# A change to a kernel

A Trainium2 kernel in Tile for eight cores. Each change is traced through the code before it is run; then its result is given, and at the end why.

## The inputs

From the reference program:

~~~python
D_MODEL = 1024
BATCH = 1
SEQ = 1024
DEPTH = 1
GRID_W = 64
MEM_LEN = 256
BRANCH_W = D_MODEL // 2
N_BRANCH = 3
DN_HEADS = 4
DN_HEAD_DIM = BRANCH_W // DN_HEADS
DN_CHUNK = 64
CONV_W = 5
CONV_PAD = CONV_W // 2
ATT_HEADS = 8
ATT_KV_HEADS = 2
ATT_GROUP = ATT_HEADS // ATT_KV_HEADS
ATT_HEAD_DIM = BRANCH_W // ATT_HEADS
ROPE_AXIS_DIM = ATT_HEAD_DIM // 2
ROPE_PAIRS = ROPE_AXIS_DIM // 2
ROPE_THETA = 10000.0
Q_BLOCK = 128
X_HEADS = 4
X_HEAD_DIM = BRANCH_W // X_HEADS
D_FF = 4 * D_MODEL
EPS = 1e-6
DN_QKV_COLS = 3 * BRANCH_W
DN_Z_COLS = BRANCH_W
DN_BETA_COLS = 2 * DN_HEADS
DN_ALPHA_COLS = 2 * DN_HEADS
ATT_Q_COLS = ATT_HEADS * ATT_HEAD_DIM
ATT_KV_COLS = ATT_KV_HEADS * ATT_HEAD_DIM
X_Q_COLS = X_HEADS * X_HEAD_DIM
GATE_COLS = N_BRANCH * D_MODEL
IN_SPLITS = (DN_QKV_COLS, DN_Z_COLS, DN_BETA_COLS, DN_ALPHA_COLS, ATT_Q_COLS, ATT_KV_COLS, ATT_KV_COLS, X_Q_COLS, GATE_COLS)
IN_COLS = sum(IN_SPLITS)
~~~

## The kernel

This version passes the check below.

~~~python
import numpy as np
import ml_dtypes
import concourse.bass as bass
from concourse import mybir
from concourse.libnrt import PhysicalAddress, get_dma_mask_from_physical, logical_to_physical_core_id
F32 = mybir.dt.float32
BF = mybir.dt.bfloat16
ACT = mybir.ActivationFunctionType
ALU = mybir.AluOpType
AX = mybir.AxisListType
GROUPS = [list(range(8))]
EPS = 1e-6
def input_shard_spec():
    return {}
def _tables():
    bf = ml_dtypes.bfloat16
    p = np.arange(128)
    eye = np.eye(128, dtype=np.float32)
    rev = eye[::-1].copy()
    le = (p[:, None] <= p[None, :]).astype(np.float32)
    gt = (p[:, None] > p[None, :]).astype(np.float32)
    ones = np.ones((128, 128), np.float32)
    neg = np.where(p[None, :] < p[:, None], -30000.0, 0.0).astype(np.float32)
    masks = []
    b = 1
    while b < 128:
        m = (((p[:, None] // b) % 2 == 1) & (p[None, :] // b == p[:, None] // b - 1)).astype(np.float32)
        masks.append(m)
        b *= 2
    cb = np.concatenate([eye, rev, ones, le, gt, np.tile(neg, (1, 4))] + masks, axis=1).astype(bf)
    cf = np.concatenate([le, gt, ones, eye], axis=1).astype(np.float32)
    inv = 10000.0 ** (-np.arange(16, dtype=np.float64) / 16)
    rope = np.zeros((2, 128, 2, 8, 64), np.float32)
    for d in range(2):
        t = np.arange(1024) if d == 0 else 1023 - np.arange(1024)
        ang = np.stack([(t // 64)[:, None] * inv, (t % 64)[:, None] * inv], 1)
        c, s = np.cos(ang), np.sin(ang)
        cc = np.stack([c, c], 2).reshape(1024, 64)
        ss = np.stack([s, -s], 2).reshape(1024, 64)
        rope[d, :, 0] = cc.reshape(8, 128, 64).transpose(1, 0, 2)
        rope[d, :, 1] = ss.reshape(8, 128, 64).transpose(1, 0, 2)
    perm = np.stack([eye, rev]).astype(bf)
    z = np.zeros_like(eye)
    xsel = np.stack([np.concatenate([eye, z], 1), np.concatenate([z, rev], 1)]).astype(bf)
    flag = np.array([[0.0], [1.0]], np.float32)
    return cb, cf, rope.reshape(2, 128, 1024), perm, xsel, flag
def blk(j):
    return slice(j * 128, (j + 1) * 128)
def flat(ap):
    return ap.rearrange("p a b -> p (a b)")
def tri(ap, a):
    return ap.rearrange("p (a b) -> p a b", a=a)
def kernel(tc, ins, outs):
    nc = tc.nc
    out = outs[0]
    x, mem, w_in = ins["x"], ins["mem"], ins["w_in"]
    cb_d, cf_d, rope_d, perm_d, xsel_d, flag_d = [nc.inline_tensor(t, name=n) for t, n in zip(_tables(), ["tcb", "tcf", "trope", "tperm", "txsel", "tflag"])]
    pid = nc.partition_id()
    dr = pid % 2
    hd = pid // 2
    left, right = "left", "right"
    def pool(name, side, **kw):
        with tc.using_default_side(side):
            cm = tc.sbuf_pool(name=name, **kw)
            return cm, cm.__enter__()
    cst_cm, cst = pool("cst", left, bufs=1)
    wst_cm, wst = pool("wst", left, bufs=5)
    p1w_cm, p1w = pool("p1w", right, bufs=1)
    wA, wB, wC = [p1w.tile([128, 4, 1024], BF, tag=t, bufs=1, name=t) for t in ("wA", "wB", "wC")]
    p1b_cm, p1b = pool("p1b", right, bufs=1)
    p1a_cm, p1a = pool("p1a", left, bufs=1)
    ps_cm = tc.psum_pool(name="ps", bufs=1)
    ps = ps_cm.__enter__()
    def PM(nm, dt=F32):
        return ps.tile([128, 512 if dt == F32 else 1024], dt, tag="mm", bufs=4, name=nm)
    def PF(nm, dt=F32):
        return ps.tile([128, 512 if dt == F32 else 1024], dt, tag="fl", bufs=4, name=nm)
    mm = nc.tensor.matmul
    tp = nc.tensor.transpose
    tt = nc.vector.tensor_tensor
    stt = nc.vector.scalar_tensor_tensor
    ts = nc.vector.tensor_scalar
    act = nc.scalar.activation
    gtt = nc.gpsimd.tensor_tensor
    def row8(ap):
        return ap.unsqueeze(1).to_broadcast([128, 8, 128])
    def col(ap, n=8, m=128):
        return ap.unsqueeze(2).to_broadcast([128, n, m])
    one1 = cst.tile([1, 2], F32, name="one1")
    nc.vector.memset(one1[:], 1.0)
    act(one1[:, 1:2], one1[:, 0:1], ACT.Sqrt)
    perm = cst.tile([128, 128], BF, name="perm")
    nc.sync.dma_start(out=perm[:], in_=perm_d[bass.ds(dr, 1), :, :].rearrange("o p f -> p (o f)"))
    cb = cst.tile([128, 2048], BF, name="cb")
    ident, revI, ones_b = cb[:, 0:128], cb[:, 128:256], cb[:, 256:384]
    ULb, UGb = cb[:, 384:512], cb[:, 512:640]
    neg4 = cb[:, 640:1152]
    def lmask(l):
        return cb[:, 1152 + 128 * l:1280 + 128 * l]
    qr = p1a.tile([128, 16, 64], BF, name="qr")
    dgr = p1a.tile([128, 2, 5, 128], BF, tag="f4", bufs=5, name="dgr")
    ksq = p1a.tile([128, 2, 512], BF, tag="sq", bufs=2, name="ksq")
    wqkv = [p1a.tile([128, 8, 128], BF, name="wqkv%d" % i) for i in range(3)]
    pc = p1a.tile([128, 3, 516], BF, name="pc")
    diag = p1a.tile([128, 3, 5, 128], BF, name="diag")
    xT = p1a.tile([128, 8, 1024], BF, name="xT")
    R = p1a.tile([128, 514], F32, name="R")
    wxq = p1a.tile([128, 8, 128], BF, name="wxq")
    rows = p1a.tile([39, 128], BF, name="rows")
    for i, nm in enumerate(("mix_norm_w", "mem_norm_w", "ffn_norm_w")):
        nc.scalar.dma_start(out=rows[8 * i:8 * i + 8, :], in_=ins[nm][0, :].rearrange("(k p) -> k p", p=128))
    for i in range(3):
        nc.gpsimd.dma_start(out=rows[24 + 5 * i:29 + 5 * i, :], in_=ins["dn_conv_w"][0, :, bass.ds(hd * 128 + 512 * i, 128)])
    scb = cst.tile([128, 2], BF, name="scb")
    scal = cst.tile([128, 4], F32, name="scal")
    nc.scalar.dma_start(out=scb[:, 0:1], in_=ins["dn_a_log"][0, bass.ds(dr, 1), bass.ds(hd, 1)].to_broadcast([128, 1]))
    nc.scalar.dma_start(out=scb[:, 1:2], in_=ins["dn_dt_bias"][0, bass.ds(dr, 1), bass.ds(hd, 1)].to_broadcast([128, 1]))
    nc.scalar.dma_start(out=scal[:, 0:1], in_=flag_d[bass.ds(dr, 1), :].to_broadcast([128, 1]))
    qkw = cst.tile([128, 2, 64], F32, name="qkw")
    nc.gpsimd.dma_start(out=qkw[:, 0], in_=ins["q_norm_w"][0:1, :].to_broadcast([128, 64]))
    nc.gpsimd.dma_start(out=qkw[:, 1], in_=ins["k_norm_w"][0:1, :].to_broadcast([128, 64]))
    def wcols(c0, n):
        return w_in[0, :, bass.ds(c0, n)].rearrange("(k p) c -> p k c", p=128)
    xts = []
    xbig = [wst.tile([128, 4, 1024], BF, tag="w", name="xt") for _ in range(2)]
    for j in range(8):
        t = xbig[j // 4][:, j % 4]
        nc.sync.dma_start(out=t, in_=x[0, bass.ds((j + dr * (7 - 2 * j)) * 128, 128), :])
        xts.append(t)
        if j == 1:
            nc.sync.dma_start(out=cb[:, 0:384], in_=cb_d[:, 0:384])
        if j == 4:
            nc.sync.dma_start(out=wqkv[1][:], in_=wcols(hd * 128 + 512, 128))
    watt = p1a.tile([128, 8, 194], BF, name="watt")
    nc.sync.dma_start(out=watt[:, :, 0:64], in_=wcols(pid * 64 + 2064, 64))
    nc.sync.dma_start(out=watt[:, :, 64:128], in_=wcols((pid // 4) * 64 + 2576, 64))
    nc.sync.dma_start(out=watt[:, :, 128:192], in_=wcols((pid // 4) * 64 + 2704, 64))
    nc.sync.dma_start(out=watt[:, :, 192:193], in_=wcols(dr * 4 + hd + 2048, 1), allow_slow_non_contiguous=True)
    nc.sync.dma_start(out=watt[:, :, 193:194], in_=wcols(dr * 4 + hd + 2056, 1), allow_slow_non_contiguous=True)
    cf = cst.tile([128, 512], F32, name="cf")
    nc.sync.dma_start(out=cf[:], in_=cf_d[:, :])
    U_le, U_gt, ones_f, ident_f = [cf[:, blk(i)] for i in range(4)]
    nc.sync.dma_start(out=cb[:, 384:2048], in_=cb_d[:, 384:2048])
    rope = p1a.tile([128, 2, 8, 64], F32, name="rope")
    xown = cst.tile([128, 1024], BF, name="xown")
    nc.sync.dma_start(out=xown[:], in_=x[0, bass.ds(pid * 128, 128), :])
    mts = [p1b.tile([128, 1024], BF, tag="memt", bufs=2, name="memt") for _ in range(2)]
    wkv = p1b.tile([128, 8, 256], BF, name="wkv")
    xsel = cst.tile([128, 256], BF, name="xsel")
    dnw = cst.tile([128, 128], BF, name="dnw")
    fnw = cst.tile([128, 1024], BF, name="fnw")
    def late_loads(tok):
        def ld(dst, src, c):
            nc.gpsimd.tensor_copy(c, tok)
            nc.sync.dma_start(out=dst, in_=src)
        ld(rope[:].rearrange("p a b c -> p (a b c)"), rope_d[bass.ds(dr, 1), :, :].rearrange("o p f -> p (o f)"), rope[0:1, 0, 0, 0:1])
        ld(wqkv[0][:], wcols(hd * 128, 128), wqkv[0][0:1, 0, 0:1])
        ld(wqkv[2][:], wcols(hd * 128 + 1024, 128), wqkv[2][0:1, 0, 0:1])
        ld(wxq[:], wcols(hd * 128 + 2832, 128), wxq[0:1, 0, 0:1])
        for j in range(2):
            ld(mts[j][:], mem[0, j * 128:(j + 1) * 128, :], mts[j][0:1, 0:1])
        for a in range(2):
            ld(wkv[:, :, blk(a)], ins["w_mem_kv"][0, :, bass.ds(hd * 128 + 512 * a, 128)].rearrange("(k p) c -> p k c", p=128), wkv[0:1, 0, 128 * a:128 * a + 1])
        ld(xsel[:], xsel_d[bass.ds(pid // 4, 1), :, :].rearrange("o p f -> p (o f)"), xsel[0:1, 0:1])
        ld(dnw[:], ins["dn_norm_w"][0:1, :].to_broadcast([128, 128]), dnw[0:1, 0:1])
        ld(fnw[:], ins["final_norm_w"][:].unsqueeze(0).to_broadcast([128, 1024]), fnw[0:1, 0:1])
    gch = {}
    gorder = (1, 2, 3, 0, 4, 5, 6)
    def load_gate(after=None):
        c = gorder[len(gch)]
        t = wst.tile([128, 8, 512], BF, tag="w", bufs=5, name="wg")
        c0 = 1536 if c == 0 else 3344 + 512 * (c - 1)
        if after is not None:
            gw = nc.gpsimd.tensor_copy(t[0:1, 0, 0:1], after)
        nc.sync.dma_start(out=t[:], in_=w_in[0, :, c0:c0 + 512].rearrange("(k p) c -> p k c", p=128))
        gch[c] = t
        return gw if after is not None else None
    wbr, wo = {}, []
    def load_br(n, pl, bufs):
        t = pl.tile([128, 4, 1024], BF, tag="w", bufs=bufs, name="wb")
        src = ins["w_branch"][0, n]
        nc.sync.dma_start(out=t[:], in_=src.rearrange("(k p) c -> p k c", p=128))
        wbr[n] = t
    wup, wdn = [], []
    def load_up(pl, bufs, tag="w"):
        c = len(wup)
        t = pl.tile([128, 8, 512], BF, tag=tag, bufs=bufs, name="wup")
        return wup.append(t), t, ins["w_up"][0, :, c * 512:(c + 1) * 512].rearrange("(k p) c -> p k c", p=128)
    def load_dn(pl, bufs, tag="w"):
        c = len(wdn)
        t = pl.tile([128, 4, 1024], BF, tag=tag, bufs=bufs, name="wdn")
        return wdn.append(t), t, ins["w_down"][0, c * 512:(c + 1) * 512, :].rearrange("(k p) c -> p k c", p=128)
    def load(f, pl, bufs, after=None, tag="w"):
        _, t, src = f(pl, bufs, tag)
        if after is not None:
            nc.gpsimd.tensor_copy(t[0:1, 0, 0:1], after)
        nc.sync.dma_start(out=t[:], in_=src)
    Ya = cst.tile([128, 8, 192], BF, name="Ya")
    Yo = cst.tile([128, 8, 128], BF, name="Yo")
    Ra = cst.tile([128, 8, 192], BF, name="Ra")
    Ro = cst.tile([128, 8, 128], BF, name="Ro")
    gT = cst.tile([128, 3, 8, 128], BF, name="gT")
    zs = cst.tile([128, 4, 128], BF, name="zs")
    xoT = cst.tile([128, 8, 128], BF, name="xoT")
    wvec = cst.tile([128, 39], F32, name="wvec")
    wmix, wmem, wffn = wvec[:, 0:8], wvec[:, 8:16], wvec[:, 16:24]
    nhalf = cst.tile([128, 16], F32, name="nhalf")
    nc.gpsimd.memset(nhalf[:], -0.5)
    epsc = cst.tile([128, 1], F32, name="epsc")
    nc.gpsimd.memset(epsc[:], EPS)
    nc.gpsimd.memset(pc[:, :, 0:2], 0.0)
    def rsq(o, i, n, scale):
        nc.gpsimd.tensor_scalar(o, i, scale, EPS, ALU.mult, ALU.add)
        gtt(o, o, nhalf[:, 0:n], ALU.pow)
    sm = cst.tile([128, 12, 8], F32, name="sm")
    sp, g, nal, bet, bk2, kbs, vbs = [sm[:, i] for i in range(7)]
    nc.vector.tensor_copy(scal[:, 1:3], scb[:])
    ss = cst.tile([128, 16], F32, name="ss")
    rs = cst.tile([128, 16], F32, name="rs")
    def sumsq(t, c, on_act):
        jk = p1a.tile([128, 1024], BF, tag="junk", bufs=1, name="junk")
        if on_act:
            act(jk[:], t, ACT.Square, accum_out=ss[:, c:c + 1])
        else:
            nc.vector.tensor_tensor_reduce(jk[:], t, t, 1.0, 0.0, ALU.mult, ALU.add, ss[:, c:c + 1])
    def xpose(h):
        for d2 in range(4):
            pt = PM("ptx", BF)
            for dd in range(2):
                d = d2 * 2 + dd
                for j in range(4):
                    tp(pt[:, dd * 512 + j * 128:dd * 512 + j * 128 + 128], xts[4 * h + j][:, blk(d)], perm[:])
            if h == 0 and d2 == 0:
                pw = PF("prow", BF)
                tp(pw[:, 0:39], rows[:], ident[0:39, 0:39])
                nc.vector.tensor_copy(wvec[:], pw[:, 0:39])
            for dd in range(2):
                d = d2 * 2 + dd
                o = xT[:, d, h * 512:(h + 1) * 512]
                i = pt[:, dd * 512:dd * 512 + 512]
                if dd and d2 in (1, 3):
                    act(o, i, ACT.Copy, scale=wmix[:, d:d + 1])
                else:
                    ts(o, i, wmix[:, d:d + 1], None, ALU.mult)
    for j in range(4):
        sumsq(xts[j], j, j % 2 == 0)
    sumsq(xts[4], 4, True)
    act(rs[:, 0:5], ss[:, 0:5], ACT.Sqrt, scale=1.0 / 1024, bias=epsc[:])
    nc.vector.reciprocal(rs[:, 0:5], rs[:, 0:5])
    xpose(0)
    rhi = cst.tile([128, 2, 8], BF, name="rhi")
    nc.vector.tensor_copy(rhi[:, 0, 0:5], rs[:, 0:5])
    tt(rhi[:, 1, 0:5], rs[:, 0:5], rhi[:, 0, 0:5], ALU.subtract)
    for e in range(2):
        tt(dgr[:, e], perm[:].unsqueeze(1).to_broadcast([128, 5, 128]), col(rhi[:, e, 0:5], 5), ALU.mult)
    xh = p1a.tile([128, 8, 2], BF, name="xh")
    ph = PF("pxh")
    for d in range(8):
        mm(ph[:, 2 * d:2 * d + 2], xts[4][:, blk(d)], perm[:, 0:2], start=True, stop=True)
    tt(xh[:], tri(ph[:, 0:16], 8), col(wmix, 8, 2), ALU.mult)
    wCf = flat(wC[:])
    cv, kR, kS, qvS = tri(wCf[:, 0:1536], 3), wCf[:, 1536:2048], wCf[:, 2048:2560], tri(wCf[:, 2560:3584], 2)
    qvR = tri(wB[:, 3], 2)
    qT, kT, vT = (cv[:, 0], qvR[:, 0]), (cv[:, 1], kR), (cv[:, 2], qvR[:, 1])
    def bk(t, j):
        return t[j // 4][:, blk(j % 4)]
    def pair_send(dst, src, nm):
        with tc.collective(replica_groups=GROUPS, shared_outs=[dst], sems=1, stream=nm) as cc:
            (recv,) = cc.sems
            for arm in tc.SwitchCoreId([mybir.EngineType.Pool], n=128):
                rank = arm.logical % 8
                peer = logical_to_physical_core_id(arm.logical - rank + (rank ^ 1), arm.node_id_4, trn_type="TRN2")
                to = PhysicalAddress.from_phys(peer)
                mask = get_dma_mask_from_physical(int(arm) % 128, peer)
                cc.remote_dma(dst, src, remote_sem=recv, pid=to.pnc, routing_id=to.rid, dma_engine_mask=mask)
            cc.wait_inc(recv, 16, acquire=[dst])
    def qkv_proj(i, ph=None):
        pp = PM("ppq") if i == 1 else PF("ppq")
        for k in range(8):
            mm(pp[:], wqkv[i][:, k], xT[:, k, 0:512], start=k == 0, stop=k == 7)
        ph = PF("pph") if ph is None else ph
        for k in range(8):
            mm(ph[:, 0:2], wqkv[i][:, k], xh[:, k], start=k == 0, stop=k == 7)
        return pp, ph
    def qkv_fin(i, t):
        pp, ph = t
        tt(pc[:, i, 2:514], pp[:], R[:, 0:512], ALU.mult)
        tt(pc[:, i, 514:516], ph[:, 0:2], R[:, 512:514], ALU.mult)
    def conv(i, snd):
        pp = PM("ppc") if i == 1 else PF("ppc")
        for t in range(5):
            ci = mm(pp[:], diag[:, i, t], pc[:, i, t:t + 512], start=t == 0, stop=t == 4)
        if i == 1:
            act(snd[:, ::-1], pp[:], ACT.Silu)
            return ci, act(cv[:, i], pp[:], ACT.Silu)
        with tc.issue_after(tti.ins):
            act(snd[:, ::-1], pp[:], ACT.Silu)
            act(cv[:, i], pp[:], ACT.Silu)
    kp = qkv_proj(1)
    xpose(1)
    weff = cst.tile([128, 3, 5], F32, name="weff")
    wdf = cst.tile([128, 3, 5], F32, name="wdf")
    cw3 = tri(wvec[:, 24:39], 3)
    tt(wdf[:], cw3[:, :, ::-1], cw3, ALU.subtract)
    stt(flat(weff[:]), flat(wdf[:]), scal[:, 0:1], wvec[:, 24:39], ALU.mult, ALU.add)
    for i in (1, 0, 2):
        for t in range(5):
            nc.gpsimd.tensor_scalar(diag[:, i, t], ident, weff[:, i, t:t + 1], 1.0, ALU.mult, ALU.mult)
    pp = PF("prr")
    for e in range(2):
        mm(pp[:, 0:512], ones_b, flat(dgr[:, e, 0:4]), start=e == 0, stop=e == 1)
    nc.vector.tensor_copy(R[:, 0:512], pp[:, 0:512])
    pp = PF("prr")
    for e in range(2):
        mm(pp[:, 0:2], ones_b, dgr[:, e, 4, 0:2], start=e == 0, stop=e == 1)
    nc.vector.tensor_copy(R[:, 512:514], pp[:, 0:2])
    qkv_fin(1, kp)
    ki, ka = conv(1, kS)
    with tc.issue_after(ka.ins):
        nali = act(nal[:, 0:1], scal[:, 1:2], ACT.Exp)
    with tc.issue_after(nali.ins):
        spd = act(one1[:, 1:2], one1[:, 0:1], ACT.Softplus)
    pair_send(kR, kS, "k")
    for j in range(5, 8):
        sumsq(xts[j], j, True)
    rsq(rs[:, 5:8], ss[:, 5:8], 3, 1.0 / 1024)
    sumsq(xown[:], 8, False)
    late_loads(kR[0:1, 0:1])
    rsq(rs[:, 8:9], ss[:, 8:9], 1, 1.0 / 1024)
    for _ in range(2):
        load_gate(kR[0:1, 0:1])
    permf = p1a.tile([128, 128], F32, name="permf")
    nc.vector.tensor_copy(permf[:], perm[:])
    pp = PF("prl")
    with tc.issue_after(ki.ins):
        mm(pp[:, 0:8], permf[:], rs[:, 0:8], start=True, stop=True)
    rsl = cst.tile([128, 8], F32, name="rsl")
    nc.vector.tensor_copy(rsl[:], pp[:, 0:8])
    pa = p1a.tile([128, 8, 192], F32, name="pa")
    ab = cst.tile([128, 8, 2], F32, name="ab")
    pas = []
    def pa_copy(j2):
        for jj in range(2):
          with tc.issue_after(spd.ins):
            j = j2 * 2 + jj
            act(pa[:, j, :], pas[j2][:, jj * 256:jj * 256 + 192], ACT.Copy, scale=rsl[:, j:j + 1])
    for j2 in range(4):
        pp = PM("ppa")
        for jj in range(2):
            j = j2 * 2 + jj
            for k in range(8):
                mm(pp[:, jj * 256:jj * 256 + 194], xT[:, k, blk(j)], watt[:, k, :], start=k == 0, stop=k == 7)
        tt(ab[:, 2 * j2:2 * j2 + 2], tri(pp[:], 2)[:, :, 192:194], col(rsl[:, 2 * j2:2 * j2 + 2], 2, 2), ALU.mult)
        pas.append(pp)
        if j2 < 3:
            pa_copy(j2)
        else:
            tt(pa[:, 6:8], tri(pp[:], 2)[:, :, 0:192], col(rsl[:, 6:8], 2, 192), ALU.mult)
    pls, pns = [], []
    for h in range(2):
        tt(ksq[:, h], kT[h], kT[h], ALU.mult)
        if h == 0:
            pn2 = PF("pn")
        pn = pn2[:, 4 * h:4 * h + 4]
        for j in range(4):
            mm(pn[:, j:j + 1], ksq[:, h, blk(j)], ones_b[:, 0:1], start=True, stop=True)
        pl = PM("plt")
        for j in range(4):
            pli = mm(pl[:, blk(j)], kT[h][:, blk(j)], kT[h][:, blk(j)], start=True, stop=True)
        pls.append(pl)
        pns.append(pn)
    with tc.issue_after(pli.ins):
        qps = [qkv_proj(0, pn2[:, 16:18])]
    spi = act(sp, ab[:, :, 1], ACT.Softplus, bias=scal[:, 2:3])
    ts(g, sp, nal[:, 0:1], -1.0, ALU.mult, ALU.mult)
    gU = p1a.tile([128, 2, 8, 128], BF, tag="f4", bufs=5, name="gU")
    ghi = cst.tile([128, 2, 8], BF, name="ghi")
    nc.vector.tensor_copy(ghi[:, 0], g)
    tt(ghi[:, 1], g, ghi[:, 0], ALU.subtract)
    for h in range(2):
        for e in range(2):
            gi = tt(gU[:, e, 4 * h:4 * h + 4], ULb.unsqueeze(1).to_broadcast([128, 4, 128]), col(ghi[:, e, 4 * h:4 * h + 4], 4), ALU.mult)
    pg = PF("pg")
    mm(pg[:, 0:8], U_le, g, start=True, stop=True)
    mm(pg[:, 8:16], U_gt, g, start=True, stop=True)
    mm(pg[:, 16:24], ones_f, g, start=True, stop=True)
    DT = tri(wA[:, 0], 8)
    D = p1a.tile([128, 8, 128], BF, name="D")
    eg = cst.tile([128, 24], F32, name="eg")
    act(eg[:], pg[:, 0:24], ACT.Exp)
    act(bet, ab[:, :, 0], ACT.Tanh, scale=0.5)
    ts(bet, bet, 0.5, 0.5, ALU.mult, ALU.add)
    for h in range(2):
        pp = PM("pD")
        for j in range(4):
            for e in range(2):
                mm(pp[:, blk(j)], gU[:, e, 4 * h + j], UGb, start=e == 0, stop=False)
            pdi = mm(pp[:, blk(j)], neg4[:, 0:128], ident, start=False, stop=True)
        dex = act(flat(D[:, 4 * h:4 * h + 4]), pp[:], ACT.Exp)
    xo = p1a.tile([128, 1024], BF, tag="junk", bufs=1, name="xo")
    hTo = cst.tile([128, 8, 128], BF, tag="acc", bufs=1, name="hTo")
    ts(xo[:], xown[:], rs[:, 8:9], None, ALU.mult)
    pto = PF("pto", BF)
    for d in range(8):
        tp(pto[:, blk(d)], xo[:, blk(d)], ident)
    for h in range(2):
        pp = PF("pdt")
        for e in range(2):
            mm(pp[:], UGb, flat(gU[:, e, 4 * h:4 * h + 4]), start=e == 0, stop=False)
        pdl = mm(pp[:], ident, neg4, start=False, stop=True)
        act(flat(DT[:, 4 * h:4 * h + 4]), pp[:], ACT.Exp)
    nn = cst.tile([128, 16], F32, name="nn")
    kth = cst.tile([128, 16], F32, name="kth")
    kq = cst.tile([128, 8], F32, name="kq")
    GD = p1a.tile([128, 8, 128], BF, name="GD")
    L = tri(wA[:, 1], 8)
    LTm = [p1a.tile([128, 8, 128], BF, tag="sq", bufs=2, name="Lm0")]
    T, TT = tri(wA[:, 2], 8), tri(wA[:, 3], 8)
    for h in range(2):
        sl = slice(4 * h, 4 * h + 4)
        pn, pl = pns[h], pls[h]
        tt(flat(GD[:, sl]), pl[:], flat(D[:, sl]), ALU.mult)
        ts(nn[:, sl], pn[:, 0:4], EPS, None, ALU.add)
        nc.vector.reciprocal(kq[:, sl], nn[:, sl])
        tt(bk2[:, sl], bet[:, sl], kq[:, sl], ALU.mult)
        tt(kbs[:, sl], bk2[:, sl], eg[:, sl], ALU.mult)
        li = tt(L[:, sl], GD[:, sl], col(bk2[:, sl], 4), ALU.mult)
        tt(LTm[0][:, sl], L[:, sl], lmask(0).unsqueeze(1).to_broadcast([128, 4, 128]), ALU.mult)
        tt(T[:, sl], ident.unsqueeze(1).to_broadcast([128, 4, 128]), LTm[0][:, sl], ALU.subtract)
        pt = PM("ptt", BF)
        for j in range(4):
            tp(pt[:, blk(j)], T[:, 4 * h + j], ident)
        tti = nc.scalar.copy(flat(TT[:, sl]), pt[:, 0:512])
    xqT = p1b.tile([128, 512], BF, name="xqT")
    pxq = PF("pxq")
    with tc.issue_after(pdl.ins):
        for k in range(8):
            mm(pxq[:], wxq[:, k], xT[:, k, 0:512], start=k == 0, stop=k == 7)
    with tc.issue_after(li.ins):
        qkv_fin(0, qps[0])
    gtt(kth[:, 0:8], nn[:, 0:8], nhalf[:, 0:8], ALU.pow)
    gtt(vbs, bet, kth[:, 0:8], ALU.mult)
    gtt(wkv[:], wkv[:], col(wmem, 8, 256), ALU.mult)
    f4 = lambda nm: p1a.tile([128, 8, 2, 64], F32, tag="f4", bufs=5, name=nm)
    cwc, cws, qks, qn = f4("cwc"), f4("cws"), f4("qks"), f4("qn")
    for a, c in enumerate((cwc, cws)):
        for b in range(2):
            gtt(c[:, :, b], rope[:, a], qkw[:, b].unsqueeze(1).to_broadcast([128, 8, 64]), ALU.mult)
    qk = pa[:, :, 0:128].rearrange("p a (b c) -> p a b c", b=2)
    act(qks[:], qk, ACT.Square)
    ssq = cst.tile([128, 16], F32, name="ssq")
    vaug = p1b.tile([128, 8, 65], BF, name="vaug")
    nc.gpsimd.tensor_copy(vaug[:, :, 0:64], pa[:, :, 128:192])
    nc.gpsimd.memset(vaug[:, :, 64:65], 1.0)
    nP2 = [tri(wB[:, i], 8) for i in range(3)]
    def halves(t, h, b):
        v = flat(t[:, 4 * h:4 * h + 4]).rearrange("p (m t b) -> p t m b", t=2, b=b)
        return v[:, 0], v[:, 1]
    def pview(ap, b):
        return ap.rearrange("p (m b) -> p m b", b=b)
    def zero_half(l):
        for h in range(2):
            nc.gpsimd.memset(halves(nP2[l % 3], h, 1 << l)[0], 0.0)
    for l in range(1, 4):
        zero_half(l)
    for l in range(1, 5):
        m = p1b.tile([128, 8, 128], BF, tag="ltm", bufs=6, name="LTm")
        for h in range(2):
            mi = tt(m[:, 4 * h:4 * h + 4], L[:, 4 * h:4 * h + 4], lmask(l).unsqueeze(1).to_broadcast([128, 4, 128]), ALU.mult)
        LTm.append(m)
        if l == 1:
            with tc.issue_after(mi.ins):
                tt(xqT[:], pxq[:], R[:, 0:512], ALU.mult)
            with tc.issue_after(mi.ins):
                tt(hTo[:], tri(pto[:], 8), col(wmix), ALU.mult)
            with tc.issue_after(mi.ins):
                nc.vector.tensor_reduce(ssq[:], qks[:].rearrange("p a b c -> p (a b) c"), AX.X, ALU.add)
            rsq(ssq[:], ssq[:], 16, 1.0 / 64)
    lvs, nps = {}, {}
    def odd(ap, b, w):
        return ap.rearrange("p (m t b) -> p t m b", t=2, b=b)[:, w]
    def own_units():
        for c in gorder:
            pp = PF("pgt")
            if c == 0:
                for k in range(8):
                    mm(pp[:], hTo[:, k], gch[c][:, k], start=k == 0, stop=k == 7)
                zt = cst.tile([128, 512], BF, tag="zt", bufs=1, name="zt")
                act(zt[:], pp[:], ACT.Tanh, scale=0.5)
                ts(zt[:], zt[:], 1.0, 0.5, ALU.add, ALU.mult)
                tt(zt[:], pp[:], zt[:], ALU.mult)
                gtt(zs[:], tri(zt[:], 4), dnw[:].unsqueeze(1).to_broadcast([128, 4, 128]), ALU.mult)
                yield
            else:
                for n in range(4):
                    for k in range(8):
                        mm(pp[:, blk(n)], gch[c][:, k, blk(n)], hTo[:, k], start=k == 0, stop=k == 7)
                    if n == 1:
                        yield
                act(flat(gT[:, (c - 1) // 2, ((c - 1) % 2) * 4:((c - 1) % 2) * 4 + 4]), pp[:], ACT.Tanh, scale=0.5)
                yield
        pt = PF("pto2", BF)
        for d in range(8):
            tp(pt[:, blk(d)], xown[:, blk(d)], ident)
        nc.scalar.copy(flat(xoT[:]), pt[:])
        yield
    gens = {"own": own_units()}
    def fill(*names):
        for n in names:
            next(gens[n], None)
    def drain(n):
        for _ in gens[n]:
            pass
    for l in range(1, 7):
        if l == 2:
            qkv_fin(2, qkv_proj(2))
            conv(0, qvS[:, 0])
            conv(2, qvS[:, 1])
            pair_send(qvR, qvS, "qv")
            gwi = load_gate(qvR[0:1, 0, 0:1])
            for _ in range(4):
                load_gate()
            load_br(0, wst, 5)
            for l2 in (5, 6):
                m = p1b.tile([128, 8, 128], BF, tag="ltm", bufs=6, name="LTm")
                with tc.issue_after(gwi.ins):
                    for h in range(2):
                        gtt(m[:, 4 * h:4 * h + 4], L[:, 4 * h:4 * h + 4], lmask(l2).unsqueeze(1).to_broadcast([128, 4, 128]), ALU.mult)
                LTm.append(m)
        elif l != 6:
            fill("own")
        b = 1 << l
        nP = nP2[l % 3]
        for h in range(2):
            pp = PM("pinv")
            for j in range(4):
                mm(pp[:, j * 64:j * 64 + 64], LTm[l][:, 4 * h + j], odd(TT[:, 4 * h + j], b, 1), start=True, stop=True)
            npi = nps[l] = nc.scalar.mul(halves(nP, h, b)[1], pview(pp[:, 0:256], b), -1.0)
        for h in range(2):
            if l < 6:
                p3 = PM("pinv3")
                for j in range(4):
                    mm(p3[:, j * 64:j * 64 + 64], T[:, 4 * h + j], odd(nP[:, 4 * h + j], b, 1), start=True, stop=True)
                e = halves(TT, h, b)[1]
                p4 = PM("pinv2")
                for j in range(4):
                    mm(p4[:, j * 64:j * 64 + 64], nP[:, 4 * h + j], odd(T[:, 4 * h + j], b, 0), start=True, stop=True)
                tt(e, pview(p3[:, 0:256], b), e, ALU.add)
                e = halves(T, h, b)[0]
                lv = lvs[l] = tt(e, pview(p4[:, 0:256], b), e, ALU.add)
            else:
                p3 = PM("pinv3")
                for j in range(4):
                    mm(p3[:, j * 64:j * 64 + 64], T[:, 4 * h + j], odd(nP[:, 4 * h + j], b, 1), start=True, stop=True)
                e = halves(TT, h, b)[1]
                lve = tt(e, pview(p3[:, 0:256], b), e, ALU.add)
        if l < 4:
            zero_half(l + 3)
    for b in range(2):
        with tc.issue_after(lvs[2].ins):
            tt(qn[:, :, b], pa[:, :, b * 64:b * 64 + 64], tri(ssq[:], 8)[:, :, b].unsqueeze(2).to_broadcast([128, 8, 64]), ALU.mult)
    mg4 = "p a b c -> p (a b c)"
    gtt(qks[:].rearrange(mg4), qn[:].rearrange(mg4), cwc[:].rearrange(mg4), ALU.mult)
    qn2 = f4("qn2")
    with tc.issue_after(lvs[3].ins):
        tt(qn2[:].rearrange(mg4), qn[:].rearrange(mg4), cws[:].rearrange(mg4), ALU.mult)
    hx = "p a b (x h c) -> p (a b x) h c"
    o5 = qr[:].rearrange("p a (x h c) -> p (a x) h c", x=2, h=2)
    t5 = qks[:].rearrange(hx, x=2, h=2)
    s5 = qn2[:].rearrange(hx, x=2, h=2)
    if True:
        for hh in range(2):
            gtt(o5[:, :, hh], t5[:, :, hh], s5[:, :, 1 - hh], ALU.add)
    qsq = p1a.tile([128, 1024], BF, tag="sq", bufs=2, name="qsq")
    with tc.issue_after(lv.ins):
      for h in range(2):
        tt(qsq[:, h * 512:(h + 1) * 512], qT[h], qT[h], ALU.mult)
    pq = PF("pnq")
    for j in range(8):
        mm(pq[:, j:j + 1], qsq[:, blk(j)], ones_b[:, 0:1], start=True, stop=True)
    with tc.issue_after(nps[1].ins):
        for j in range(2):
            sumsq(mts[j][:], 9 + j, True)
    rsq(rs[:, 9:11], ss[:, 9:11], 2, 1.0 / 1024)
    aqT = p1b.tile([65, 1024], BF, name="aqT")
    akT = p1b.tile([65, 1024], BF, name="akT")
    nc.gpsimd.memset(akT[64:65, :], 1.0)
    ptk0, ptv0 = PM("ptk", BF), PM("ptv", BF)
    for j in range(4):
        tp(ptk0[:, blk(j)], kT[0][:, blk(j)], ident)
    for j in range(4):
        pki = tp(ptv0[:, blk(j)], vT[0][:, blk(j)], ident)
    for b, dst in ((0, aqT), (1, akT)):
        pt = PF("pta", BF)
        for j in range(8):
            with tc.issue_after(pki.ins):
                tp(pt[0:64, blk(j)], qr[:, 2 * j + b], ident)
        nc.scalar.copy(dst[0:64, :], pt[0:64, :])
    p1a_cm.__exit__(None, None, None)
    wup_cm, wupp = pool("wup", left, bufs=3, reuse_waits="tile")
    load_br(2, wupp, 3)
    for c in range(2):
        t = wupp.tile([128, 4, 1024], BF, tag="w", bufs=3, name="wo")
        nc.sync.dma_start(out=t[:], in_=ins["w_out"][0, c * 512:(c + 1) * 512, :].rearrange("(k p) c -> p k c", p=128))
        wo.append(t)
    load_br(1, wst, 5)
    p1d_cm, p1d = pool("p1d", right, bufs=1, reuse_waits="tile")
    p1c_cm, p1c = pool("p1c", right, bufs=1, reuse_waits="tile")
    def T2(nm, dt=BF, shape=(128, 8, 128)):
        return p1c.tile(list(shape), dt, tag="b2", bufs=2, name=nm)
    def T4(nm, dt=BF, shape=(128, 8, 256)):
        return p1c.tile(list(shape), dt, tag="b4", bufs=5, name=nm)
    ATK, vk, qI = T4("ATK"), T4("vk"), T4("qI")
    mT = p1d.tile([128, 8, 256], BF, name="mT")
    dgm = p1d.tile([128, 2, 128], F32, name="dgm")
    Rm = p1d.tile([128, 256], F32, name="Rm")
    mkT = p1d.tile([128, 256], BF, name="mkT")
    mv = p1d.tile([128, 2, 129], BF, name="mv")
    xm = cst.tile([128, 4], F32, name="xm")
    dxm = p1d.tile([128, 4, 128], BF, name="dxm")
    pxT = p1d.tile([128, 2, 512], BF, name="pxT")
    dv = nc.vector.partition_id() % 2
    def mem_units():
        for j in range(2):
            nc.gpsimd.tensor_scalar(dgm[:, j], ident_f, rs[:, 9 + j:10 + j], 1.0, ALU.mult, ALU.mult)
        nc.gpsimd.memset(mv[:, :, 128:129], 1.0)
        for j in range(2):
            pt = PF("ptm", BF)
            for d in range(8):
                tp(pt[:, blk(d)], mts[j][:, blk(d)], ident)
            nc.scalar.copy(mT[:, :, blk(j)], tri(pt[:], 8))
            yield
        pp = PF("prm")
        mm(pp[:, 0:256], ones_f, flat(dgm[:]), start=True, stop=True)
        nc.scalar.copy(Rm[:], pp[:, 0:256])
        yield
        pp = PF("pmk")
        for k in range(8):
            mm(pp[:, 0:256], wkv[:, k, 0:128], mT[:, k], start=k == 0, stop=k == 7)
        tt(mkT[:], pp[:, 0:256], Rm[:], ALU.mult)
        yield
        pp = PF("pmv")
        for j in range(2):
            for k in range(8):
                mm(pp[:, blk(j)], mT[:, k, blk(j)], wkv[:, k, 128:256], start=k == 0, stop=k == 7)
        for j in range(2):
            act(mv[:, j, 0:128], pp[:, blk(j)], ACT.Copy, scale=rs[:, 9 + j:10 + j])
        yield
        for q in range(2):
            pp = PF("pxs")
            for j in range(2):
                mm(pp[:, j * 256:j * 256 + 256], xqT[:, blk(2 * q + j)], mkT[:], start=True, stop=True)
            nc.vector.tensor_reduce(xm[:, 2 * q:2 * q + 2], tri(pp[:], 2), AX.X, ALU.max)
        for j in range(4):
            nc.gpsimd.tensor_scalar(dxm[:, j], ident, xm[:, j:j + 1], -1.0, ALU.mult, ALU.mult)
        nc.gpsimd.memset(Ya[:, :, 64:192], 0.0)
        yield
        yield
        for m in range(2):
            pp = PF("pxt")
            mm(pp[:], mkT[:, blk(m)], xqT[:], start=True, stop=False)
            mm(pp[:], ones_b, flat(dxm[:]), start=False, stop=True)
            act(pxT[:, m], pp[:], ACT.Exp, scale=128.0 ** -0.5)
        yield
        yield
        for q in range(2):
            po = PF("pxo")
            for j in range(2):
                for m in range(2):
                    mm(po[:, j * 256:j * 256 + 129], pxT[:, m, blk(2 * q + j)], mv[:, m], start=m == 0, stop=m == 1)
            rec = cst.tile([128, 4], F32, tag="rec", bufs=2, name="rec")
            nc.vector.reciprocal(rec[:, 0:2], tri(po[:], 2)[:, :, 128])
            for j in range(2):
                jj = 2 * q + j
                ts(Ya[:, bass.ds(dv * (7 - 2 * jj) + jj, 1), 64:192], po[:, j * 256:j * 256 + 128].unsqueeze(1), rec[:, j:j + 1], None, ALU.mult)
        yield
    mx = cst.tile([128, 8], F32, name="mx")
    mx2 = cst.tile([128, 8, 2], F32, name="mx2")
    dmx = p1d.tile([128, 8, 128], BF, name="dmx")
    def att_units():
        def maxes(j):
            for h2 in range(2):
                pp = PF("psm") if j < 4 else PM("psm")
                mm(pp[:], aqT[0:64, blk(j)], akT[0:64, h2 * 512:(h2 + 1) * 512], start=True, stop=True)
                nc.vector.tensor_reduce(mx2[:, j, h2:h2 + 1], pp[:], AX.X, ALU.max)
            tt(mx[:, j:j + 1], mx2[:, j, 0:1], mx2[:, j, 1:2], ALU.max)
            nc.gpsimd.tensor_scalar(dmx[:, j], ident, mx[:, j:j + 1], -1.0, ALU.mult, ALU.mult)
        for j in range(4):
            maxes(j)
            yield
        pTs = ([], [])
        def maxrow(h):
            pp = PM("pmr")
            mm(pp[64:65, :], ones_b[:, 0:1], flat(dmx[:, 4 * h:4 * h + 4]), start=True, stop=True)
            nc.scalar.copy(aqT[64:65, h * 512:(h + 1) * 512], pp[64:65, :])
        def probs(h, k2):
            pT = p1b.tile([128, 2, 512], BF, tag="ltm", bufs=6, name="pT")
            for kk in range(2):
                pp = PM("pst")
                mm(pp[:], akT[:, blk(2 * k2 + kk)], aqT[:, h * 512:(h + 1) * 512], start=True, stop=True)
                act(pT[:, kk], pp[:], ACT.Exp, scale=0.125)
            pTs[h].append(pT)
        def values(h):
            po = PM("pov")
            for j in range(4):
                for k in range(8):
                    mm(po[:, j * 128:j * 128 + 65], pTs[h][k // 2][:, k % 2, blk(j)], vaug[:, k], start=k == 0, stop=k == 7)
            rec = cst.tile([128, 4], F32, tag="rec", bufs=2, name="rec")
            nc.vector.reciprocal(rec[:], tri(po[:], 4)[:, :, 64])
            for j in range(4):
                jj = 4 * h + j
                ts(Ya[:, bass.ds(dv * (7 - 2 * jj) + jj, 1), 0:64], po[:, j * 128:j * 128 + 64].unsqueeze(1), rec[:, j:j + 1], None, ALU.mult)
        maxrow(0)
        for k2 in range(4):
            maxes(4 + k2)
            probs(0, k2)
            yield
        maxrow(1)
        for k2 in range(2):
            probs(1, k2)
            yield
        values(0)
        yield
        for k2 in range(2, 4):
            probs(1, k2)
            yield
        values(1)
        yield
    gens.update(mem=mem_units(), att=att_units())
    egd = T2("egd")
    for h in range(2):
        pt = PM("ptk", BF) if h else ptk0
        for j in range(4 * h):
            tp(pt[:, blk(j)], kT[h][:, blk(j)], ident)
        sl = slice(4 * h, 4 * h + 4)
        tt(vk[:, sl, 128:256], tri(pt[:, 0:512], 4), col(kbs[:, sl], 4), ALU.mult)
        for j in range(4):
            act(ATK[:, 4 * h + j, 128:256], pt[:, blk(j)], ACT.Copy, scale=eg[:, 8 + 4 * h + j:9 + 4 * h + j])
        pt = PM("ptv", BF) if h else ptv0
        for j in range(4 * h):
            tp(pt[:, blk(j)], vT[h][:, blk(j)], ident)
        if h:
            tt(vk[:, sl, 0:128], tri(pt[:, 0:512], 4), col(vbs[:, sl], 4), ALU.mult)
        else:
            for j in range(4):
                act(vk[:, j, 0:128], pt[:, blk(j)], ACT.Copy, scale=vbs[:, j:j + 1])
        pp = PM("pat")
        for j in range(4):
            mm(pp[:, blk(j)], kT[h][:, blk(j)], qT[h][:, blk(j)], start=True, stop=True)
        tt(ATK[:, sl, 0:128], tri(pp[:], 4), DT[:, sl], ALU.mult)
        tt(egd[:, sl], ident.unsqueeze(1).to_broadcast([128, 4, 128]), col(eg[:, sl], 4), ALU.mult)
        pp = PM("pre")
        mm(pp[:], ones_b, flat(egd[:, sl]), start=True, stop=True)
        tt(qI[:, sl, 0:128], tri(pp[:], 4), tri(qT[h], 4), ALU.mult)
        gtt(qI[:, sl, 128:256], ident.unsqueeze(1).to_broadcast([128, 4, 128]), col(eg[:, 16 + 4 * h:20 + 4 * h], 4), ALU.mult)
    ts(nn[:, 8:16], pq[:, 0:8], EPS, 128.0, ALU.add, ALU.mult)
    gtt(kth[:, 8:16], nn[:, 8:16], nhalf[:, 8:16], ALU.pow)
    uw, QM = T4("uw"), T4("QM")
    S = T2("S")
    def do_uw(j2):
        pp = PM("puw")
        for jj in range(2):
            j = 2 * j2 + jj
            mm(pp[:, jj * 256:jj * 256 + 256], TT[:, j], vk[:, j], start=True, stop=True)
        nc.scalar.copy(flat(uw[:, 2 * j2:2 * j2 + 2]), pp[:])
    def do_qm(j2):
        pp = PM("pqm")
        for jj in range(2):
            j = 2 * j2 + jj
            mm(pp[:, jj * 256:jj * 256 + 256], uw[:, j, 128:256], ATK[:, j], start=True, stop=True)
        tt(flat(QM[:, 2 * j2:2 * j2 + 2]), flat(qI[:, 2 * j2:2 * j2 + 2]), pp[:], ALU.subtract)
    def scan(j):
        if j < 7:
            pp = PM("psc")
            mm(pp[:, 0:128], ATK[:, j, 128:256], uw[:, j, 0:128], start=True, stop=j == 0)
            if j:
                mm(pp[:, 0:128], QM[:, j, 128:256], S[:, j], start=False, stop=True)
            nc.scalar.copy(S[:, j + 1], pp[:, 0:128])
        po = PM("po")
        mm(po[:, 0:128], ATK[:, j, 0:128], uw[:, j, 0:128], start=True, stop=j == 0)
        if j:
            mm(po[:, 0:128], QM[:, j, 0:128], S[:, j], start=False, stop=True)
        ts(Yo[:, bass.ds(dv * (7 - 2 * j) + j, 1), :], po[:, 0:128].unsqueeze(1), kth[:, 8 + j:9 + j], None, ALU.mult)
    do_uw(0)
    do_uw(1)
    do_qm(0)
    do_uw(2)
    scan(0)
    do_qm(1)
    scan(1)
    do_uw(3)
    scan(2)
    do_qm(2)
    scan(3)
    do_qm(3)
    for j in range(4, 8):
        scan(j)
    with tc.collective(replica_groups=GROUPS, shared_outs=[Ro[:]], sems=1, stream="o") as cc:
        (recv,) = cc.sems
        inc = cc.remote_dma_broadcast_einops(Ro[:], Yo[:], remote_sem=recv, rearrange="R p S f -> S p R f")
        cc.wait_inc(recv, inc, acquire=[Ro[:]])
    for t in ("wA", "wB", "wC"):
        load(load_up, p1w, 1, Yo[0:1, 0, 0:1], tag=t)
    p1c_cm.__exit__(None, None, None)
    wu2_cm, wu2 = pool("wu2", left, bufs=1, reuse_waits="tile")
    sq0 = cst.tile([128, 1], F32, name="sq0")
    for _ in range(3):
        load(load_up, wu2, 3, Yo[0:1, 0, 0:1])
    for _ in range(4):
        fill("own", "att")
    for _ in range(4):
        fill("att", "mem")
    for _ in range(3):
        fill("att", "mem", "own")
    pdn = PF("pdn")
    mm(pdn[:], ident, Ro[:, 0:8:2, :], start=True, stop=False)
    mm(pdn[:], revI, Ro[:, 1:8:2, :], start=False, stop=True)
    osq = p1d.tile([128, 128], F32, name="osq")
    so = cst.tile([128, 8], F32, name="so")
    for h in range(4):
        act(osq[:], pdn[:, blk(h)], ACT.Square, accum_out=so[:, h:h + 1])
    yz = p1d.tile([128, 4, 128], F32, name="yz")
    tt(flat(yz[:]), pdn[:], flat(zs[:]), ALU.mult)
    rsq(so[:, 4:8], so[:, 0:4], 4, 1.0 / 128)
    yd = p1d.tile([128, 4, 128], BF, name="yd")
    tt(yd[:], yz[:], col(so[:, 4:8], 4), ALU.mult)
    for _ in range(5):
        fill("att", "mem", "own")
    drain("mem")
    drain("att")
    with tc.collective(replica_groups=GROUPS, shared_outs=[Ra[:]], sems=1, stream="a") as cc:
        (recv,) = cc.sems
        inc = cc.remote_dma_broadcast_einops(Ra[:], Ya[:], remote_sem=recv, rearrange="R p S f -> S p R f")
        cc.wait_inc(recv, inc, acquire=[Ra[:]])
    drain("own")
    pt = PM("ptd", BF)
    for h in range(4):
        tp(pt[:, blk(h)], yd[:, h], ident)
    ydT = cst.tile([128, 4, 128], BF, tag="zt", bufs=1, name="ydT")
    nc.scalar.copy(flat(ydT[:]), pt[:, 0:512])
    acc = cst.tile([128, 1024], F32, tag="acc", bufs=1, name="acc")
    def branch(n, yT, last=None):
        for h in range(2):
            pp = PM("pbr")
            for d in range(4):
                for k in range(4):
                    mm(pp[:, blk(d)], wbr[n][:, k, blk(4 * h + d)], yT[:, k], start=k == 0, stop=k == 3)
            last(h, flat(gT[:, n, 4 * h:4 * h + 4]), pp)
    def first(h, gt, pp):
        stt(acc[:, h * 512:(h + 1) * 512], gt, 1.0, pp[:], ALU.add, ALU.mult)
    branch(0, ydT, first)
    p1d_cm.__exit__(None, None, None)
    p1b_cm.__exit__(None, None, None)
    p2_cm, p2 = pool("p2", right, bufs=1, reuse_waits="tile")
    pp = PM("pyt")
    for m in range(4):
        for e in range(2):
            mm(pp[64 * e:64 * e + 64, blk(m)], Ra[:, 2 * m + e, 0:64], revI if e else ident, start=True, stop=True)
    yaT = p2.tile([128, 4, 128], BF, name="yaT")
    nc.scalar.copy(flat(yaT[:]), pp[:])
    yw = yaT[0:1, 0, 0:1]
    for _ in range(2):
        load(load_up, wst, 5, yw)
    load(load_dn, wst, 5, yw)
    load(load_dn, p2, 1, yw)
    for n in range(2):
        load(load_dn, wst, 5)
    for n in range(3):
        load(load_dn, wupp, 3)
    load(load_dn, p1w, 1, tag="wA")
    pp = PM("pyx")
    for h in range(4):
        mm(pp[:, blk(h)], Ra[:, 2 * h, 64:192], xsel[:, 0:128], start=True, stop=False)
        mm(pp[:, blk(h)], Ra[:, 2 * h + 1, 64:192], xsel[:, 128:256], start=False, stop=True)
    yxT = p2.tile([128, 4, 128], BF, name="yxT")
    nc.vector.tensor_copy(flat(yxT[:]), pp[:])
    mgT = p2.tile([128, 8, 128], BF, name="mgT")
    def tmp():
        return p2.tile([128, 512], F32, tag="tmp", bufs=3, name="tmp")
    def second(h, gt, pp):
        cs = slice(h * 512, (h + 1) * 512)
        t = tmp()
        stt(t[:], gt, 1.0, pp[:], ALU.add, ALU.mult)
        tt(acc[:, cs], t[:], acc[:, cs], ALU.add)
    def third(h, gt, pp):
        t = tmp()
        stt(t[:], gt, 1.0, pp[:], ALU.add, ALU.mult)
        tt(flat(mgT[:, 4 * h:4 * h + 4]), t[:], acc[:, h * 512:(h + 1) * 512], ALU.add)
    branch(1, yaT, second)
    branch(2, yxT, third)
    x2T = p2.tile([128, 8, 128], F32, name="x2T")
    hfT = p2.tile([128, 8, 128], BF, name="hfT")
    x2h = p2.tile([128, 8, 128], BF, name="x2h")
    x2l = p2.tile([128, 8, 128], BF, name="x2l")
    x2s = p2.tile([128, 8, 128], BF, name="x2s")
    for h in range(2):
        sl = slice(4 * h, 4 * h + 4)
        po = PM("pwo")
        for d in range(4):
            for k in range(8):
                mm(po[:, blk(d)], wo[k // 4][:, k % 4, blk(4 * h + d)], mgT[:, k], start=k == 0, stop=k == 7)
        stt(flat(x2T[:, sl]), po[:], 0.5, flat(xoT[:, sl]), ALU.mult, ALU.add)
        for d in range(4 * h, 4 * h + 4):
            act(hfT[:, d], x2T[:, d], ACT.Copy, scale=wffn[:, d:d + 1])
        act(flat(x2s[:, sl]), flat(x2T[:, sl]), ACT.Square)
        nc.scalar.copy(flat(x2h[:, sl]), flat(x2T[:, sl]))
        gtt(x2l[:, sl], x2T[:, sl], x2h[:, sl], ALU.subtract)
    hid = p2.tile([128, 32, 128], BF, name="hid")
    x2 = p2.tile([128, 1024], F32, name="x2")
    s2 = p2.tile([128, 10], F32, name="s2")
    for c in range(8):
        pp = PM("pup")
        for n in range(4):
            for k in range(8):
                mm(pp[:, blk(n)], wup[c][:, k, blk(n)], hfT[:, k], start=k == 0, stop=k == 7)
        rl = p2.tile([128, 512], F32, tag="tmp", bufs=3, name="rl")
        act(rl[:], pp[:], ACT.Relu)
        tt(flat(hid[:, 4 * c:4 * c + 4]), rl[:], rl[:], ALU.mult)
        if c in (3, 4):
            h = c - 3
            pr = PF("pres")
            for d in range(4):
                mm(pr[:, blk(d)], x2h[:, 4 * h + d], ident, start=True, stop=False)
                mm(pr[:, blk(d)], x2l[:, 4 * h + d], ident, start=False, stop=True)
            nc.vector.tensor_copy(x2[:, h * 512:(h + 1) * 512], pr[:])
        if c == 5:
            pr = PF("pss")
            for d in range(8):
                mm(pr[:, 0:1], x2s[:, d], ones_b[:, 0:1], start=d == 0, stop=d == 7)
            ts(s2[:, 1:2], pr[:, 0:1], 1.0 / 1024, EPS, ALU.mult, ALU.add)
            nc.vector.reciprocal(s2[:, 2:3], s2[:, 1:2])
            act(sq0[:], s2[:, 1:2], ACT.Sqrt)
    cuts = [(0, 448), (448, 768), (768, 896), (896, 1024)]
    x3 = p2.tile([128, 1024], F32, name="x3")
    yo = p2.tile([128, 1024], BF, name="yo")
    j3 = p2.tile([128, 512], BF, name="j3")
    evr = p2.tile([128, 8, 1], F32, name="evr")
    r3 = p2.tile([128, 2], F32, name="r3")
    parts = []
    for n, (a, b) in enumerate(cuts):
        pd = PM("pdown")
        for kk in range(32):
            mm(pd[:, 0:b - a], hid[:, kk], wdn[kk // 4][:, kk % 4, a:b], start=kk == 0, stop=kk == 31)
        stt(x3[:, a:b], pd[:, 0:b - a], s2[:, 2:3], x2[:, a:b], ALU.mult, ALU.add)
        if n < 3:
            act(j3[:, 0:b - a], x3[:, a:b], ACT.Square, accum_out=s2[:, 4 + n:5 + n])
        else:
            nc.vector.tensor_tensor_reduce(j3[:, 0:b - a], x3[:, a:b], x3[:, a:b], 1.0, 0.0, ALU.mult, ALU.add, s2[:, 7:8])
            act(r3[:, 0:1], s2[:, 7:8], ACT.Sqrt, scale=1.0 / 1024, bias=s2[:, 9:10])
            nc.vector.reciprocal(r3[:, 1:2], r3[:, 0:1])
        tt(yo[:, a:b], x3[:, a:b], fnw[:, a:b], ALU.mult)
        if n == 2:
            nc.vector.tensor_reduce(s2[:, 8:9], s2[:, 4:7], AX.X, ALU.add)
            ts(s2[:, 9:10], s2[:, 8:9], 1.0 / 1024, EPS, ALU.mult, ALU.add)
        if n < 3:
            e = wu2.tile([128, 8, b - a], BF, tag="w", bufs=3, name="ev%d" % n)
        else:
            e = p1w.tile([128, 8, b - a], BF, tag="wB", bufs=1, name="ev3")
        parts.append(e)
        with tc.collective(replica_groups=GROUPS, shared_outs=[e[:]], sems=1, stream="f%d" % n) as cc:
            (recv,) = cc.sems
            inc = cc.remote_dma_broadcast_einops(e[:], yo[:, a:b], remote_sem=recv, repeat="R p f -> S p R f")
            cc.wait_inc(recv, inc, acquire=[e[:]])
    with tc.collective(replica_groups=GROUPS, shared_outs=[evr[:]], sems=1, stream="fr") as cc:
        (recv,) = cc.sems
        inc = cc.remote_dma_broadcast_einops(evr[:], r3[:, 1:2], remote_sem=recv, repeat="R p f -> S p R f")
        cc.wait_inc(recv, inc, acquire=[evr[:]])
    of = out[0].rearrange("(r p) f -> p r f", p=128)
    fin = [wst.tile([128, 4, 1024], BF, tag="w", name="fin") for _ in range(2)]
    for r in range(8):
        for n, (a, b) in enumerate(cuts):
            o = fin[r // 4][:, r % 4, a:b]
            if r in (2, 4, 7) or (r == 0 and n in (1, 2)):
                act(o, parts[n][:, r], ACT.Copy, scale=evr[:, r, 0:1])
            else:
                ts(o, parts[n][:, r], evr[:, r, 0:1], None, ALU.mult)
        nc.sync.dma_start(out=of[:, r:r + 1, :], in_=fin[r // 4][:, r % 4:r % 4 + 1])
    p2_cm.__exit__(None, None, None)
    p1w_cm.__exit__(None, None, None)
    wu2_cm.__exit__(None, None, None)
    wup_cm.__exit__(None, None, None)
    ps_cm.__exit__(None, None, None)
    wst_cm.__exit__(None, None, None)
    cst_cm.__exit__(None, None, None)
~~~

## The check

Each version is built for the chip and then run in the instruction-level simulator with its race detector on. The run must end, and the outputs must be finite and agree with the reference within bounds. A version can fail by a data race, a semaphore race, a deadlock, NaN or inf, wrong values, a read of memory that it has not written, or a refusal by the build. The simulator fills memory that was never written with NaN and refuses most reads of bytes that still belong to an earlier tile. Tile gives a tile its slot at its first write; tiles of one tag take their slots in the order in which the code first writes them, while other ready work may be reordered; a deadlock over slots is found when the kernel is built.

## Change 1, to the kernel above

~~~diff
--- before.py
+++ after.py
@@ -463,19 +463,12 @@
             nc.gpsimd.memset(halves(nP2[l % 3], h, 1 << l)[0], 0.0)
     for l in range(1, 4):
         zero_half(l)
-    for l in range(1, 5):
+    def mask(l, eng):
         m = p1b.tile([128, 8, 128], BF, tag="ltm", bufs=6, name="LTm")
         for h in range(2):
-            mi = tt(m[:, 4 * h:4 * h + 4], L[:, 4 * h:4 * h + 4], lmask(l).unsqueeze(1).to_broadcast([128, 4, 128]), ALU.mult)
+            eng(m[:, 4 * h:4 * h + 4], L[:, 4 * h:4 * h + 4], lmask(l).unsqueeze(1).to_broadcast([128, 4, 128]), ALU.mult)
         LTm.append(m)
-        if l == 1:
-            with tc.issue_after(mi.ins):
-                tt(xqT[:], pxq[:], R[:, 0:512], ALU.mult)
-            with tc.issue_after(mi.ins):
-                tt(hTo[:], tri(pto[:], 8), col(wmix), ALU.mult)
-            with tc.issue_after(mi.ins):
-                nc.vector.tensor_reduce(ssq[:], qks[:].rearrange("p a b c -> p (a b) c"), AX.X, ALU.add)
-            rsq(ssq[:], ssq[:], 16, 1.0 / 64)
+    mask(1, tt)
     lvs, nps = {}, {}
     def odd(ap, b, w):
         return ap.rearrange("p (m t b) -> p t m b", t=2, b=b)[:, w]
@@ -513,6 +506,14 @@
             pass
     for l in range(1, 7):
         if l == 2:
+            with tc.issue_after(lvs[1].ins):
+                mask(2, tt)
+                tt(xqT[:], pxq[:], R[:, 0:512], ALU.mult)
+                tt(hTo[:], tri(pto[:], 8), col(wmix), ALU.mult)
+                mask(3, tt)
+                nc.vector.tensor_reduce(ssq[:], qks[:].rearrange("p a b c -> p (a b) c"), AX.X, ALU.add)
+                mask(4, tt)
+            rsq(ssq[:], ssq[:], 16, 1.0 / 64)
             qkv_fin(2, qkv_proj(2))
             conv(0, qvS[:, 0])
             conv(2, qvS[:, 1])
@@ -521,12 +522,9 @@
             for _ in range(4):
                 load_gate()
             load_br(0, wst, 5)
-            for l2 in (5, 6):
-                m = p1b.tile([128, 8, 128], BF, tag="ltm", bufs=6, name="LTm")
-                with tc.issue_after(gwi.ins):
-                    for h in range(2):
-                        gtt(m[:, 4 * h:4 * h + 4], L[:, 4 * h:4 * h + 4], lmask(l2).unsqueeze(1).to_broadcast([128, 4, 128]), ALU.mult)
-                LTm.append(m)
+            with tc.issue_after(gwi.ins):
+                mask(5, gtt)
+                mask(6, gtt)
         elif l != 6:
             fill("own")
         b = 1 << l
@@ -590,12 +588,13 @@
         tp(ptk0[:, blk(j)], kT[0][:, blk(j)], ident)
     for j in range(4):
         pki = tp(ptv0[:, blk(j)], vT[0][:, blk(j)], ident)
+    ptas = []
     for b, dst in ((0, aqT), (1, akT)):
         pt = PF("pta", BF)
         for j in range(8):
             with tc.issue_after(pki.ins):
                 tp(pt[0:64, blk(j)], qr[:, 2 * j + b], ident)
-        nc.scalar.copy(dst[0:64, :], pt[0:64, :])
+        ptas.append((dst, pt))
     p1a_cm.__exit__(None, None, None)
     wup_cm, wupp = pool("wup", left, bufs=3, reuse_waits="tile")
     load_br(2, wupp, 3)
@@ -743,7 +742,10 @@
             tt(vk[:, sl, 0:128], tri(pt[:, 0:512], 4), col(vbs[:, sl], 4), ALU.mult)
         else:
             for j in range(4):
-                act(vk[:, j, 0:128], pt[:, blk(j)], ACT.Copy, scale=vbs[:, j:j + 1])
+                vki = act(vk[:, j, 0:128], pt[:, blk(j)], ACT.Copy, scale=vbs[:, j:j + 1])
+            with tc.issue_after(vki.ins):
+                for dst, pta in ptas:
+                    nc.scalar.copy(dst[0:64, :], pta[0:64, :])
         pp = PM("pat")
         for j in range(4):
             mm(pp[:, blk(j)], kT[h][:, blk(j)], qT[h][:, blk(j)], start=True, stop=True)
@@ -751,9 +753,10 @@
         tt(egd[:, sl], ident.unsqueeze(1).to_broadcast([128, 4, 128]), col(eg[:, sl], 4), ALU.mult)
         pp = PM("pre")
         mm(pp[:], ones_b, flat(egd[:, sl]), start=True, stop=True)
-        tt(qI[:, sl, 0:128], tri(pp[:], 4), tri(qT[h], 4), ALU.mult)
+        qi = tt(qI[:, sl, 0:128], tri(pp[:], 4), tri(qT[h], 4), ALU.mult)
         gtt(qI[:, sl, 128:256], ident.unsqueeze(1).to_broadcast([128, 4, 128]), col(eg[:, 16 + 4 * h:20 + 4 * h], 4), ALU.mult)
-    ts(nn[:, 8:16], pq[:, 0:8], EPS, 128.0, ALU.add, ALU.mult)
+    with tc.issue_after(qi.ins):
+        ts(nn[:, 8:16], pq[:, 0:8], EPS, 128.0, ALU.add, ALU.mult)
     gtt(kth[:, 8:16], nn[:, 8:16], nhalf[:, 8:16], ALU.pow)
     uw, QM = T4("uw"), T4("QM")
     S = T2("S")
~~~

### Trace

1. The hunks in order.
 - Hunk 1: the loop over levels 1..4 becomes `mask(l, eng)`, with only `mask(1, tt)` called there. The writes of `xqT`, `hTo` and `ssq`, and the `rsq` on `ssq`, leave this place. Tags: `ltm` (6 slots), `acc` (1 slot); PSUM tiles `pto` and `pxq` (tag `fl`, 4 slots).
 - Hunk 2: inside the level loop at `l == 2`, under `tc.issue_after(lvs[1].ins)`, come masks 2, 3 and 4 and the three moved VectorE operations, then `rsq`.
 - Hunk 3: masks 5 and 6 go through `mask(…, gtt)` under `issue_after(gwi.ins)`.
 - Hunk 4: the copies of the two `pta` tiles into `aqT` and `akT` are put in a list.
 - Hunk 5: those copies are emitted after `vki`, at h = 0 of the ATK loop.
 - Hunk 6: `ts(nn[:, 8:16], pq…)` is queued behind `qi`.

2. Masks. Does each level find its mask? `LTm` starts with `Lm0` at index 0 and `mask(1, tt)` appends index 1. At l = 2 indices 2, 3, 4 and then 5, 6 are appended, before `mm(…, LTm[l][:, 4 * h + j], …)` of that trip. Trip 1 reads index 1, trip 2 reads index 2, trip 6 reads index 6. Six tiles fit the six `ltm` slots, and the later `pT` tiles of that tag come after all mask reads. `gtt` on `L`, `lmask` and `m` touches SBUF only, which GpSimd may do.

3. The anchor `lvs[1]`: who sets it before l = 2? In trip 1, `l < 6` holds, so `lv = lvs[l] = tt(e, …)` sets it. It is a VectorE instruction, and the block's contents are VectorE instructions too. The name exists in time.

4. `hTo`: who reads it between the old place of its write and the new one? The allocation `hTo = cst.tile([128, 8, 128], BF, tag="acc", …)` stays early, but its only writer is `tt(hTo[:], tri(pto[:], 8), col(wmix), ALU.mult)`, now in the `l == 2` branch. The reader is `own_units`. It is driven by `fill("own")`, which stands in `elif l != 6:`.
 Trip l = 1: `l == 2` is false and `l != 6` is true, so `fill("own")` runs. The generator starts with `c = gorder[0] = 1`, takes `pp = PF("pgt")`, skips the `c == 0` arm, and emits `mm(pp[:, blk(n)], gch[c][:, k, blk(n)], hTo[:, k], start=k == 0, stop=k == 7)` for n = 0 and n = 1, k = 0..7. That is 16 matmuls, all with `hTo[:, k]` as moving operand, before the yield at `n == 1`.
 Trip l = 2: only now is the write of `hTo` emitted.

5. Could something close this? Dependencies follow the order in which the code creates instructions: at the time of the 16 matmuls no write of `hTo` has been recorded, so there is no read-after-write edge. The later `tt(hTo…)` can only be seen as a write after those reads, so it is ordered behind them. Moreover that write is placed after `lvs[1]` by `issue_after`. The scheduler therefore has no licence to place it earlier than the matmuls.
 Is any other line filling those bytes under this name? A search for `hTo` finds the allocation, the `tt`, and the two matmul forms in `own_units`. The other user of tag `acc` is `acc`, allocated far later after the zt work. Nothing fills it first. The tile has not even had its first write, the point at which it gets its slot, so the matmuls read an unwritten tile.
 Is `gch[1]` at least ready? `for _ in range(2): load_gate(kR[0:1, 0:1])` loads chunks 1 and 2 before the loop, so the fill does not fail earlier on a missing key.

6. In the version before, the write of `hTo` was emitted in the mask loop at `l == 1`, ahead of the definition of `own_units` and of the level loop. The moved block removed exactly that ordering. Trips 3, 4 and 5 also fill "own", but these come after the write; only the first half of chunk 1 is exposed. Its columns would feed `gT[:, 0, 0:2]` through the Tanh emitted in trip 3, and from there the output.

7. `xqT` and `ssq`: is either read early? `xqT` is first read in `mem_units`, started by the fills after the scan. `ssq` is read by `tt(qn[:, :, b], …)` after the level loop, and its `rsq` stands behind the `tensor_reduce`. Both have their writes in time. Each moved VectorE operation takes one PSUM input, `pxq` or `pto`, and the rest from SBUF, which the Trainium skill's PSUM page permits (at most one tensor input from PSUM).

8. `fl` slots. At l = 1 the open tiles are `pto`, `pxq` and `pgt`, since `pn2` and the q projection are released by `qkv_fin(0, …)` and the reads in the h loop. At l = 2 `ppq` takes the fourth, and `pph` needs one back, such as that of `pto` or `pxq`. Their readers precede it in code and wait on `lvs[1]`, which needs `mm` tiles only. No cycle shows apart from the `hTo` fault.

9. The `pta` copies. Are the PSUM tiles kept and are the reads in time? `pq` and two `pta` tiles use three of four `fl` slots until the copies at h = 0. No chunk of `own` is open: four fills (l = 1, 3, 4, 5) finish chunks 1 and 2. The next PF tiles come with the fills after the scan. `aqT` and `akT` live in `p1b`, which outlasts `p1a`, and `qr` is read by transposes emitted before the `p1a` exit. The first reader of `aqT[0:64]` is `maxes`, after the copies.

10. `nn[:, 8:16]`: the ordering behind `qi` uses VectorE on both sides, `qi` is set in both trips of h, and `gtt(kth[:, 8:16], …)` still follows. Nothing is lost here.

11. Weighing. One fault is found, certain on every schedule: the matmuls of the first `fill("own")` at l = 1 read `hTo` before any instruction has written it. It is expected to show as a read of never-written memory, at the build's or the simulator's check; NaN in `gT` would only be its consequence. All other moves close. Forecast: the version fails by reading an unwritten tile.

Verdict before the run: it reads memory that it has not written, or goes out of bounds (chance of passing: 3 in 100).

### Result

The version read memory that it had not written, or went out of bounds.

~~~text
concourse.bass_interp.WorkerFailure: Worker process crashed during simulation: 1 (exit code 1), 2 (exit code 1), 3 (exit code 1), 5 (exit code 1), 6 (exit code 1), 7 (exit code 1), 8 (exit code 1)
Worker 1 raised RuntimeError: Attempt to read data for sbuf tensor hTo_723 (id: 76) accessed memory that's uninitialized
(The other workers' errors are in this exception's `raised`, and on stderr.)
~~~

## Trying a fix

Step 4 found it: `hTo_723` in the message of worker 1 is the tile that the 16 matmuls of trip 1's `fill("own")` read before its write in trip 2. The repair has to start filling after that write, which stays behind `lvs[1]`.

~~~diff
--- before.py
+++ after.py
@@ -526,5 +526,5 @@
                 mask(5, gtt)
                 mask(6, gtt)
-        elif l != 6:
+        if 1 < l < 6:
             fill("own")
         b = 1 << l
~~~

The fills now fall in trips 2, 3, 4 and 5, still four, and the first follows the write of `hTo`, so its matmuls wait for it. `pgt` now comes after `ppq`, `pph` and both `ppc` tiles in the four `fl` slots; their readers do not need it, so no cycle appears. `gch[1]` is loaded and its slot is released by trip 3's fill. A slot deadlock or a fault in the delayed `pta` copies remains a small risk. Chance of passing: 90 in 100.

The patched version passed the check.

The pass confirms that a first fill after the write is enough, and no slot deadlock appeared; the patched version was not run on a chip. The patch cures the fault. It keeps the masks and the three VectorE operations of the `l == 2` block behind `lvs[1]` and gives up the filling work in trip 1, now done in trip 2. Emitting the `hTo` write before the level loop would also mend it, at the price of that line's delay. The moved `pta` copies passed only together with the rest.

## Why change 1 failed

The deciding rule comes from the code and from the way Tile records dependencies: a generator body emits its reads when it is advanced, so the write has to be emitted before that. Before the change the write stood ahead of the whole level loop, and so ahead of every fill.

A chip would be harmed too (not run): the first half of chunk 1 would multiply leftover bytes, and these pass through `gT[:, 0, 0:2]` into the output.

The trace in hindsight. The forecast was right, and by the real cause. Step 4 decided it, running trips 1 and 2 by hand; its 16 matmuls recount correctly as 2 times 8. Step 7 is false where it says "Each moved VectorE operation takes one PSUM input, `pxq` or `pto`": only the `xqT` and `hTo` writes do. The `ssq` reduction reads `qks`, and masks 2 to 4 read `L` and `lmask(l)`, all in SBUF. Legality is unaffected. Step 11 left open "at the build's or the simulator's check"; the result settles the simulator. The pass of the patched version agrees with steps 8 to 10 on slots and the moved copies, though it tests none of them alone. Step 8's `pgt` is first taken there by the fill after the `l == 2` branch, behind `ppq`, `pph` and both `ppc` tiles; the early fills are again four, as in step 9, but in trips 2 to 5.

To carry over. When a write is moved into a later branch of a loop, run by hand every earlier trip that advances a generator, and check that no read inside the generator body is emitted before the moved write.
